# A change to a kernel

A Trainium2 kernel in raw Bass. Each change is traced through the code before it is run; then its result is given, and at the end why.

## The inputs

From the reference program:

~~~python
D_MODEL = 1024
BATCH = 1
SEQ = 256
DEPTH = 2
GRID_W = 64
CTX_LEN = 256
EPS = 1e-6
M_HEADS = 4
M_DH = D_MODEL // M_HEADS
M_WIDTH = M_HEADS * M_DH
M_CHUNK = 128
A_HEADS = 8
A_DH = D_MODEL // (2 * A_HEADS)
A_WIDTH = A_HEADS * 2 * A_DH
Q_BLOCK = 128
ROPE_BASE = 10000.0
H_WIDTH = D_MODEL
H_EMB = 33
H_FFN = 64
H_DECAY_MIN_PCT = 0.3
H_DECAY_MAX_PCT = 1.5
SHORT_CONV = 3
N_EXPERTS = 32
N_GROUPS = 4
TOPK_GROUPS = 1
TOP_K = 2
D_EXPERT = 512
MOE_BLOCK = 128
IN_SPLITS = (M_WIDTH, M_WIDTH, M_WIDTH, M_WIDTH, 4 * M_HEADS,
             A_WIDTH, A_WIDTH, A_WIDTH,
             H_WIDTH, H_WIDTH, H_WIDTH,
             3 * D_MODEL)
D_IN = sum(IN_SPLITS)
kernel_name = 'hybrid_mlstm_diffattn_hyena_moe_dit'
~~~

The reference program's inputs, by name, type and shape:

~~~text
x: float32 [1, 256, 1024]
c: float32 [1, 1024]
ctx: float32 [1, 256, 1024]
c_ctx: float32 [1024]
mod_w: float32 [2, 1024, 6144]
mod_b: float32 [2, 6144]
norm1_g: float32 [2, 1024]
norm2_g: float32 [2, 1024]
w_in: float32 [2, 1024, 13328]
merge_b: float32 [2, 3072]
m_conv_w: float32 [2, 3, 2048]
m_conv_b: float32 [2, 2048]
m_gate_b: float32 [2, 16]
m_norm_g: float32 [2, 256]
a_qnorm_g: float32 [2, 64]
a_knorm_g: float32 [2, 64]
a_lambda: float32 [2, 4, 64]
a_subln_g: float32 [2, 128]
h_conv_w: float32 [2, 3, 3072]
h_conv_b: float32 [2, 3072]
h_ffn_w1: float32 [2, 33, 64]
h_ffn_b1: float32 [2, 64]
h_ffn_w2: float32 [2, 64, 64]
h_ffn_b2: float32 [2, 64]
h_ffn_w3: float32 [2, 64, 2048]
h_freq: float32 [2, 64]
h_decay: float32 [2, 2048]
h_bias: float32 [2, 1024]
w_br_m: float32 [2, 1024, 1024]
w_br_a: float32 [2, 1024, 1024]
w_br_h: float32 [2, 1024, 1024]
w_out: float32 [2, 1024, 1024]
router_w: float32 [1024, 32]
router_b: float32 [32]
e_w1: float32 [2, 32, 1024, 512]
e_w3: float32 [2, 32, 1024, 512]
e_w2: float32 [2, 32, 512, 1024]
~~~

## The kernel

This version passes the check below. Parts that the changes do not touch are left out, as marked.

~~~python
import math
from contextlib import ExitStack, contextmanager
import numpy as np
import concourse.bass as bass
from concourse import mybir
P = 128
D = 1024
KC = D // P
SEQ = 256
NTOK = 2 * SEQ
DEPTH = 2
EPS = 1e-6
# ... lines 13 to 16 left out
H_EMB, H_FFN = 33, 64
# ... lines 18 to 34 left out
C_FREQ, C_FB1, C_FB2, C_GB = 213, 214, 215, 216
N_COLS = 217
# ... lines 37 to 48 left out
class Early:
# ... lines 50 to 52 left out
    def issue(self, sp, i, dst, src):
        sp.dma_start(dst, src).then_inc(self.sems[i], 16)
        self.counts[i] += 16
    def wait(self, eng, i):
        eng.wait_ge(self.sems[i], self.counts[i])
# ... lines 58 to 63 left out
class Transfers:
# ... lines 65 to 67 left out
    def issue(self, sp, i, dst, src):
        sp.dma_start(dst, src).then_inc(self.sems[i], 16)
        self.counts[i] += 16
    def wait(self, eng, i):
        eng.wait_ge(self.sems[i], self.counts[i])
class Chain:
    def __init__(self, eng, sem, base=0):
        self.eng, self.sem, self.base, self.n = eng, sem, base, 0
    def then(self, ins):
        ins.then_inc(self.sem, 1)
        self.n += 1
    def wait(self):
        self.eng.wait_ge(self.sem, self.base + self.n)
# ... lines 81 to 96 left out
    for _ in range(n):
# ... lines 98 to 100 left out
        last = pe.matmul(out, lhs(k), rhs(k), start=(k == 0), stop=(k == n - 1))
# ... lines 102 to 109 left out
def split_accumulate(pe, out, lhs, rhs, n, before=None):
# ... lines 111 to 116 left out
        last = pe.matmul(out, l_hi, r_lo, start=False, stop=(k == n - 1))
# ... lines 118 to 135 left out
def round_ahead(act, K, branch, ahead, part):
    s, raw, (hi, lo) = part_ahead(K, branch, part)
    act.wait_ge(K.early.sems[s], K.early.counts[s])
    round_off(act, hi, raw).then_inc(ahead.rounded, 1)
def split_ahead(v, K, branch, ahead, part):
    s, raw, (hi, lo) = part_ahead(K, branch, part)
    v.wait_ge(ahead.rounded, part + 1)
# ... lines 143 to 153 left out
        last = pe.matmul(out, w_hi[:, k, :], K.Hlo[:, k, t0:], start=False, stop=(k == KC - 1))
# ... lines 155 to 179 left out
def load_small(act, K):
    K.first.issue(act, 8, K.cols, K.A["d_cols"])
    K.first.issue(act, 0, K.f(163, KC * 2), K.A["cT"])
    for dst, src in filter_consts(K, 0)[2:4]:
        K.first.issue(act, 9, dst, src)
def load_first(sp, K):
    for dst, src in filter_consts(K, 0)[:2]:
        K.first.issue(sp, 12, dst, src)
    K.first.issue(sp, 5, K.X[:, :, :], K.A["xT"])
    for dst, src in filter_consts(K, 0)[4:6]:
        K.first.issue(sp, 7, dst, src)
    for u in range(3):
        K.first.issue(sp, 1 + u, *first_mod_tile(K, u))
    for dst, src in ((K.modb, K.A["d_modb"]), (K.ident, K.A["d_ident"])):
        K.first.issue(sp, 10, dst, src)
    K.first.issue(sp, 11, *filter_consts(K, 0)[6])
    K.first.issue(sp, 4, *first_mod_tile(K, 3))
def load_constants(sp, K):
# ... lines 198 to 200 left out
    for dst, src in constants:
        K.first.issue(sp, 6, dst, src)
def filter_consts(K, l):
    A = K.A
    return [(K.f(180, SEQ)[0:H_EMB, :], A["d_zT"]), (K.f(181, H_FFN)[0:H_EMB, :], A["d_fw1"][l]),
            (K.f(181.25, H_FFN)[0:H_FFN, :], A["d_fw2"][l]), (K.f(181.5, 2), A["d_negt"]),
# ... lines 207 to 212 stand in the diff
             "decay_done", "taps_made", "taps_summed", "rn_step", "spectra_done", "copied", "last_copied", "chain", "acts", "hidden", "x_squared", "x_paired", "x_summed", "rooted",
             "scaled", "act_shifted", "dve_shifted", "h_rounded", "h_split")
    with stage(nc, *names) as (consts_in, late_consts_in, ones_set, tanh_done, silu_done, modulated, rows_copied, mod_turned, mod_step, layer_done, sin_in, sin_done,
                               decay_done, taps_made, taps_summed, rn_step, spectra_done, copied, last_copied, chain, acts, hidden, x_squared, x_paired, x_summed, rooted,
# ... lines 217 to 232 stand in the diff
        sums = K.f(104, 2 * 2 * D).rearrange("p (t n) -> p t n", t=2)
# ... lines 234 to 244 stand in the diff
        @block.sync
        def _(sp):
            if first:
                load_first(sp, K)
            for s in range(2):
                K.early.issue(sp, s, *hyena_tile(K, l, s, s))
            if first:
                load_constants(sp, K)
            else:
                K.early.hand_over(sp, 3, consts_in)
                sp.sem_inc(late_consts_in, 16)
            if first:
                K.first.wait(sp, 6)
            if not first:
                sp.wait_ge(consts_in, 16)
                sp.wait_ge(late_consts_in, 16)
# ... lines 261 to 283 stand in the diff
            act.wait_ge(chain, delta_step)
            def keep(q):
                cs, ft, half = spectrum(q)
                act.wait_ge(spectra_done, q + 1)
                act.activation(K.spec[:, cs, ft, half * 512:half * 512 + 512], spectrum_bank(q), ACT.Copy).then_inc(copied, 1)
            def square_taps(d):
                act.wait_ge(taps_made, 4 + 4 * d)
                for tt in range(2):
                    c = slice((1 - d) * D, (2 - d) * D)
                    act.activation(taps2[:, tt, c], taps[:, tt, c], ACT.Square).then_inc(acts, 1)
            for m, (tt, n) in enumerate(pieces):
                if m >= 2:
# ... lines 296 to 301 stand in the diff
            act.activation(rstd, rstd, ACT.Exp, scale=-0.5).then_inc(rooted, 1)
            square_taps(1)
            act.wait_ge(rn_step, 3)
            for q in range(2):
                keep(q)
# ... lines 307 to 323 left out
            def round_granule(j):
                K.early.wait(act, 0)
# ... lines 326 to 344 left out
        def _(pe):
            def modulate(u):
                K.first.wait(pe, 1 + u)
# ... lines 348 to 358 left out
            def sum_squares(n):
                for k in range(n):
                    if n == KC:
                        pe.wait_ge(x_squared, k + 1)
                    last = pe.matmul(total, K.ones, K.H[:, k, :], start=(k == 0), stop=(k == n - 1))
                last.then_inc(x_summed, 1)
            def spectra(q):
                cs, ft, half = spectrum(q)
                if q >= 6:
                    pe.wait_ge(copied, q - 5)
                last = accumulate(pe, spectrum_bank(q), lambda t: K.dft[:, cs, t, ft * P:ft * P + P],
                                  lambda t: sums[:, t, cs * D + half * 512:cs * D + half * 512 + 512], 2)
                last.then_inc(spectra_done, 1)
            if first:
# ... lines 373 to 395 stand in the diff
                pe.wait_ge(x_paired, 1)
                sum_squares(KC // 2)
                for u in range(3):
                    modulate(u)
            pe.wait_ge(rn_step, 3)
            pe.wait_ge(rooted, 1)
            if first:
                K.first.wait(pe, 11)
            for q in range(2):
                spectra(q)
            if first:
                modulate(3)
                K.first.wait(pe, 10)
# ... lines 409 to 420 left out
        def _(v):
            ch = Chain(v, chain)
            def magnitudes():
                v.scalar_tensor_tensor(out=delta, in0=delta, scalar=-1.0, in1=delta, op0=ALU.mult, op1=ALU.max).then_inc(chain, 1)
            if first:
# ... lines 426 to 431 left out
                v.wait_ge(silu_done, 1)
                v.tensor_scalar(sil.rearrange("p k (s n) -> p (k s) n", s=2),
                                th.rearrange("p k (s a) -> p (k s) a", a=1).to_broadcast([P, 2 * KC, COPIES]), 0.5, None,
                                ALU.mult).then_inc(silu_done, 1)
# ... lines 436 to 464 stand in the diff
                v.wait_ge(x_squared, KC)
                v.tensor_tensor(K.H[:, 0:4, :], K.H[:, 0:4, :], K.H[:, 4:8, :], ALU.add).then_inc(x_paired, 1)
            for m, (tt, n) in enumerate(pieces):
                v.wait_ge(decay_done, m + 1)
                v.wait_ge(hidden, m + 1)
                v.tensor_tensor(taps[:, tt, n * 512:n * 512 + 512], K.ps[:, 2 + m % 4, :], decay[m % 2], ALU.mult).then_inc(taps_made, 1)
# ... lines 471 to 474 left out
            v.memset(taps[0:1, 0, D:2 * D], 0.0).then_inc(rn_step, 1)
            v.wait_ge(rn_step, 1)
            v.tensor_tensor(sums[:, :, 0:D], taps[:, :, 0:D], taps[:, :, D:2 * D], ALU.add).then_inc(rn_step, 1)
            v.tensor_tensor(sums[:, :, D:2 * D], taps[:, :, 0:D], taps[:, :, D:2 * D], ALU.subtract).then_inc(rn_step, 1)
# ... lines 479 to 484 left out
            v.tensor_tensor(taps2[:, 0, 0:D], taps2[:, 0, 0:D], taps2[:, 0, D:2 * D], ALU.add).then_inc(rn_step, 1)
            if first:
# ... lines 487 to 489 left out
                K.first.wait(v, 10)
# ... lines 491 to 493 left out
                for s in range(2):
                    v.scalar_tensor_tensor(out=K.gain[:, 0, 0, :, s], in0=K.mod[:, SC1:SC1 + KC, s], scalar=1.0,
                                           in1=K.cols[:, 0, C_N1:C_N1 + KC], op0=ALU.add, op1=ALU.mult).then_inc(mod_step, 1)
                v.wait_ge(mod_step, 5)
                v.wait_ge(ones_set, 3 + DEPTH)
# ... lines 499 to 526 left out
def stage_hyena(nc, K, l):
# ... lines 528 to 531 left out
    with stage(nc, *names) as (tile_in0, tile_in1, tile_used, projected, centred, convolved, z_ready, z_turned,
# ... lines 533 to 538 left out
        K.merge_ahead = ahead = Ahead(nc, f"merge{l}2")
# ... lines 540 to 561 left out
        def _(sp):
# ... lines 563 to 588 left out
            else:
                prefetch(sp, KC, load, lambda u: sp.wait_ge(w_split, u * 3 + 3), K.early, tile_in)
# ... lines 591 to 594 left out
        def _(pe):
# ... lines 596 to 603 left out
            def turn(u, s):
# ... lines 605 to 650 left out
        def _(act):
# ... lines 652 to 667 left out
            def centre(u, s, j):
# ... lines 669 to 675 left out
                act.activation(out, projection(j, s), ACT.Identity, scale=K.cols[:, l, bass.ds(col, 1)],
                               bias=K.cols[:, l, bass.ds(u + (C_HCB + 8 * j), 1)]).then_inc(centred, 1)
# ... lines 678 to 711 left out
        def _(v):
# ... lines 713 to 722 left out
            def convolve(ch, u, s, j):
                src, dst = seqs(projection(j, s)), seqs((x0[s], x1, vv)[j])
# ... lines 725 to 728 left out
                ch.wait()
# ... lines 730 to 735 left out
            def mix(ch, u, s):
# ... lines 737 to 744 left out
                ch.wait()
                v.tensor_tensor(yr, yr, tmp, ALU.subtract).then_inc(mixed, 1)
                v.tensor_tensor(yi, yi, tmp2, ALU.add).then_inc(mixed, 1)
            def output(ch, u, s):
# ... lines 749 to 752 left out
                ch.wait()
# ... lines 754 to 802 left out
def stage_merge(nc, K, l, branch, first):
# ... lines 804 to 806 left out
    with stage(nc, "tile_in0", "tile_in1", "cond_in", "cond_tanh", "cond_ready", "mod_in0", "mod_in1", "modulated", "mod_step", "first_rounded", "gate_split", "w_rounded", "w_split", "y_rounded", "y_split", "projected", "tanh_done", "gated",
# ... lines 808 to 813 left out
        K.mix_ahead = following = Ahead(nc, f"mix{l}{branch}")
# ... lines 815 to 900 left out
        def _(act):
# ... lines 902 to 929 left out
            K.early.wait(act, 0)
# ... lines 931 to 937 left out
            elif branch == 1:
                K.early.wait(act, 3)
# ... lines 940 to 948 left out
        def _(v):
# ... lines 950 to 1013 left out
            if (l, branch) in ((0, 0), (1, 1)):
# ... lines 1015 to 1021 left out
                for gl, half, sc, g in gains:
                    for st in streams:
                        v.scalar_tensor_tensor(out=K.gain[:, gl, half, :, st], in0=K.mod[:, 48 * gl + sc:48 * gl + sc + KC, st], scalar=1.0,
                                               in1=K.cols[:, gl, g:g + KC], op0=ALU.add, op1=ALU.mult).then_inc(mod_step, 1)
# ... lines 1026 to 1029 left out
def stage_out(nc, K, l):
    t0, ns = spans(l)
    nt = ns * SEQ
    with stage(nc, "tile_in0", "tile_in1", "projected", "added", "squared", "summed", "w_rounded", "w_split", "y_rounded",
# ... lines 1034 to 1042 left out
        def _(sp):
            def load(u, s):
                sp.dma_start(*out_tile(K, l, u, s)).then_inc(tile_in[s], 16)
            prefetch(sp, KC // 2, load, lambda u: sp.wait_ge(w_split, u + 1), K.early, tile_in)
# ... lines 1047 to 1054 left out
        def _(pe):
            pe.sem_inc(added, 4 * ns)
            for u in range(KC // 2):
# ... lines 1058 to 1060 left out
                for c in range(2):
                    pe.wait_ge(added, (u * 2 + c + 1) * ns)
# ... lines 1063 to 1120 left out
def stage_attention(nc, K, l):
# ... lines 1122 to 1130 left out
    with stage(nc, *names) as (consts_in, tile_in0, tile_in1, lam_step, lam_sum, q_projected, k_projected, v_projected,
# ... lines 1132 to 1136 left out
        K.merge_ahead = ahead = Ahead(nc, f"merge{l}1")
# ... lines 1138 to 1173 left out
        def _(pe):
# ... lines 1175 to 1221 left out
            def turn(u, n):
# ... lines 1223 to 1285 left out
        def _(act):
# ... lines 1287 to 1304 left out
            def square(u, j):
                act.wait_ge((q_projected, k_projected)[j], u + 1)
                act.activation(sq[j][:, starts[j]:], K.ps[:, j, starts[j]:], ACT.Square).then_inc(squared, 1)
# ... lines 1308 to 1386 left out
        def _(v):
            v.tensor_tensor(prod, K.lam4[:, l, 0:4:2], K.lam4[:, l, 1:4:2], ALU.mult).then_inc(lam_step, 1)
            v.tensor_scalar(gsub, K.cols[:, l, C_SUB:C_SUB + 1], 1.0 - lam_init, None, ALU.mult).then_inc(lam_step, 1)
# ... lines 1390 to 1410 left out
            def unit(u, s, first=False, then=True, last=False):
# ... lines 1412 to 1418 left out
                ch.wait()
# ... lines 1420 to 1422 left out
                ch.wait()
# ... lines 1424 to 1431 left out
                for n, (q0, keys) in enumerate(qtiles):
                    v.wait_ge(scored, u * nq + n + 1)
                    ch.then(v.tensor_reduce(st[:, n, 2, :], K.ps[:, 4:6, 0:keys], AX.X, ALU.max))
                    ch.wait()
# ... lines 1436 to 1440 left out
                    ch.wait()
# ... lines 1442 to 1447 left out
                    ch.wait()
# ... lines 1449 to 1467 left out
def stage_mlstm(nc, K, l):
# ... lines 1469 to 1476 left out
    with stage(nc, *names) as (raw_in0, raw_in1, w_rounded, w_split, qk_projected, centred, tapped, tanhed, qk_ready, v_projected,
# ... lines 1478 to 1488 left out
        first = [t0, t0, 0, 0]
# ... lines 1490 to 1494 left out
        K.merge_ahead = ahead = Ahead(nc, f"merge{l}0")
# ... lines 1496 to 1508 left out
        banks = [K.ps[:, 4, :], K.ps[:, 5, :], K.ps[:, 6, :], K.ps[:, 6, :]]
# ... lines 1510 to 1533 left out
        def _(pe):
# ... lines 1535 to 1593 left out
            def mix(h):
                for n, (t, d) in enumerate(outs):
# ... lines 1596 to 1599 left out
                    src = sources(t, d)
                    bank = K.ps[:, 4 + n % 4, 0:257]
                    accumulate(pe, bank, lambda i: W[d][:, src[i], t * P:t * P + P], lambda i: V[:, src[i], :],
                               len(src)).then_inc(summed, 1)
            def turn(h):
# ... lines 1605 to 1634 left out
        def _(act):
# ... lines 1636 to 1649 left out
            def prepare(h):
                def centre(j):
# ... lines 1652 to 1655 left out
                    act.activation(qk[j][:, j % 2, first[j]:], K.ps[:, j, first[j]:], ACT.Identity,
                                   scale=K.cols[:, l, bass.ds(col, 1)],
                                   bias=K.cols[:, l, bass.ds(h * 2 + (C_MCB + 8 * (j // 2) + j % 2), 1)]).then_inc(centred, 1)
# ... lines 1659 to 1743 left out
        def _(v):
# ... lines 1745 to 1754 left out
            def gate_scans():
                v.wait_ge(gates_ahead.done, 1)
                v.tensor_scalar(g, K.ps[:, GATE_BANK, :], K.cols[:, l, C_GB:C_GB + 1], None, ALU.add).then_inc(biased, 1)
# ... lines 1758 to 1782 left out
            def prepare(h, which):
                for j in which:
# ... lines 1785 to 1788 left out
                    src = K.ps[:, j, first[j]:].rearrange("p (s t) -> p s t", s=n)
# ... lines 1790 to 1818 left out
            def weights(h):
# ... lines 1820 to 1829 left out
                def bound(n):
# ... lines 1831 to 1907 left out
def expert_tiles(K, l, e, s):
    up = lambda kib: K.f(kib, KC * D_EXP).rearrange("p (k f) -> p k f", k=KC)
    down = lambda kib: K.f(kib, 4 * D).rearrange("p (f d) -> p f d", f=4)
# ... lines 1911 to 1913 left out
def stage_moe(nc, K, l):
# ... lines 1915 to 1919 left out
    S = SLOT // 2
    HF = D_EXP // 2
    OVER_STEP = 4
    over_steps = -(-((A - 1) // (S + 1)) // OVER_STEP)
    n_over = over_steps * OVER_STEP
    names = ("rooted", "scaled", "normed", "v_normed", "h_split", "slots_ready", "rows_made", "rows_copied", "diags", "w_ready", "pt_ready", "y_rounded", "y_split", "consts_in", "logits", "logits_copied", "logits_turned", "exped", "routed", "counted", "h_turned",
             "h_copied", "onehot", "gathered", "sorted_", "starts_turned", "starts_ready",
# ... lines 1927 to 1939 stand in the diff
        w2_in = [w2_in0, w2_in1]
        w1, w3, w2 = ([expert_tiles(K, l, 0, s)[i][0] for s in range(2)] for i in range(3))
        xg = [K.f(16 + 2 * s, KC * S).rearrange("p (k t) -> p k t", k=KC) for s in range(2)]
        th = [K.f(20 + s, HF) for s in range(2)]
        part, g = K.f(22, HF), K.f(23, HF)
        gT = [K.f(24 + s, HF).rearrange("p (j h t) -> p j h t", j=2, h=2) for s in range(2)]
        y = [K.f(26 + 2 * s, D // 2) for s in range(2)]
# ... lines 1947 to 1962 left out
        def block_of(blocks, q):
            return next(m for m, b in enumerate(blocks + group) if b[0] + (len(blocks) - sum(x[2] for x in blocks) if m >= len(blocks) else 0) == q)
# ... lines 1965 to 1991 left out
        def refill_direct(sp, k, s, freed=None, parts=range(3)):
            for i in parts:
# ... lines 1994 to 1998 left out
                elif isinstance(k, int) and k + 2 == N_EXP - 1:
                    dst, src = expert_tiles(K, l, k + 2, s)[2]
                    for f, landed in ((0, w2_in[s]), (2, w2_rest)):
                        sp.dma_start(dst[:, f:f + 2, :], src[:, f:f + 2, :]).then_inc(landed, 16)
# ... lines 2003 to 2084 left out
        def seat(v, k, s):
            slot = slot_at[:, bass.ds(k, 1)]
            if not (isinstance(k, int) and k < 2):
                v.wait_ge(combined, k - 1)
# ... lines 2089 to 2103 left out
        with nc.Block() as block:
# ... lines 2105 to 2112 left out
            turns = first_turns + early_turns + late_turns
# ... lines 2114 to 2157 left out
            def _(pe):
                keep_busy(pe, K, 3, 3 if ns == 2 else 2)
                pe.wait_ge(consts_in, 16)
                def turn(n):
# ... lines 2162 to 2214 left out
                def gather_early():
                    pe.wait_ge(early_marked, 1)
                    for d in range(KC):
# ... lines 2218 to 2221 left out
                        if d % 4 == 3:
                            last.then_inc(early_made, 1)
                if direct:
                    gather_early()
                    pe.wait_ge(early_copied, 2)
# ... lines 2227 to 2252 left out
            def _(act):
                act.activation(rstd, total, ACT.Ln, scale=1.0 / D, bias=K.eps).then_inc(rooted, 1)
# ... lines 2255 to 2264 left out
                def rounded(ns_):
                    for m in ns_:
                        act.wait_ge(h_turned, m + 1)
                        i, d = place(turns[m])
                        act.activation(h_hi[:, i, d], turn_bank(turns[m]), ACT.Copy).then_inc(h_copied, 1)
# ... lines 2270 to 2279 left out
                if direct:
                    act.preload_act_table(ACT.Exp)
                    both_xg = K.f(16, 2 * KC * S).rearrange("p (s k t) -> p k s t", s=2, k=KC)
                    for m in range(2):
                        act.wait_ge(early_made, m + 1)
                        act.activation(both_xg[:, 4 * m:4 * m + 4], K.ps[:, 2 + m, :].rearrange("p (k s t) -> p k s t", k=4, s=2),
                                       ACT.Copy).then_inc(early_copied, 1)
# ... lines 2287 to 2299 left out
            def _(v):
                ch = Chain(v, chain)
                def do(ins):
                    ch.then(ins)
                    ch.wait()
# ... lines 2305 to 2313 left out
                def rest(n):
                    v.wait_ge(h_copied, turns.index(n) + 1)
# ... lines 2316 to 2338 left out
                ch.wait()
# ... lines 2340 to 2356 left out
                ch.wait()
# ... lines 2358 to 2361 left out
                if direct:
                    within = counts[:, 0:T * 32].rearrange("p (t e) -> p t e", e=32)[:, :, 0:2]
                    do(v.scalar_tensor_tensor(out=early_rank, in0=within, scalar=1.0, in1=both[:, :, 0:2], op0=ALU.add, op1=ALU.mult))
                    v.tensor_tensor(early_oh.rearrange("p t (s n) -> p t s n", s=2),
                                    slot_iota[:, 1:S + 1].rearrange("p (a b n) -> p a b n", a=1, b=1).to_broadcast([P, T, 2, S]),
                                    early_rank.rearrange("p t (s a) -> p t s a", a=1).to_broadcast([P, T, 2, S]),
                                    ALU.is_equal).then_inc(early_marked, 1)
# ... lines 2369 to 2503 left out
        if direct:
            LAST, OPEN = 8, 2
            FIRST = N_EXP - LAST
            with nc.Block() as block:
                number = lambda eng: eng.value_load(ints[0:1, OVER_N:OVER_N + 1], min_val=0, max_val=n_over)
                @block.sync
                def _(sp):
# ... lines 2511 to 2520 left out
                    with sp.Fori(0, over_steps) as i:
                        with sp.If(n > i * OVER_STEP):
                            for b in (i * OVER_STEP + j for j in range(OVER_STEP)):
                                e = sp.value_load(ints[0:1, bass.ds(b + OVER_E, 1)], min_val=0, max_val=N_EXP - 1)
                                for (dst, src), used, landed in zip(expert_tiles(K, l, e, 0), (o_half, o_up, o_down), (o_in1, o_in3, o_in2)):
                                    sp.wait_ge(used, b + 1)
                                    sp.dma_start(dst, src).then_inc(landed, 16)
# ... lines 2528 to 2531 left out
                    for j in range(KC // 2):
                        sp.wait_ge(added, 2 * j + 2)
                        sp.dma_start(K.A["outT"][:, 2 * j:2 * j + 2, :], K.X[:, 2 * j:2 * j + 2, SEQ:]).then_inc(result_out, 16)
                    sp.wait_ge(result_out, KC // 2 * 16)
                @block.tensor
                def _(pe):
# ... lines 2538 to 2545 left out
                    def expert(k, s, first=False):
                        pe.wait_ge(taken, k + 1)
                        raise_both(pe, k, s)
                        if first:
                            pe.wait_ge(y_split, 1)
                            combine(0, begin=True).then_inc(combined, 1)
                        pe.wait_ge(y_split, k)
                        combine(1 - s).then_inc(combined, 1)
                        turn_one(pe, k)
                        lower_whole(pe, k, s)
                    def finish(k, s, end=False):
                        pe.wait_ge(y_split, k + 1)
                        combine(s, end=end).then_inc(combined, 1)
# ... lines 2559 to 2567 left out
                    with pe.Fori(0, over_steps) as i:
                        with pe.If(n > i * OVER_STEP):
                            for b in (i * OVER_STEP + j for j in range(OVER_STEP)):
# ... lines 2571 to 2582 left out
                                pe.wait_ge(o_split, b + 1)
                                combine(0).then_inc(o_combined, 1)
                    for m in range(LAST):
# ... lines 2586 to 2591 left out
                        if k == N_EXP - 1:
# ... lines 2593 to 2595 left out
                            pe.wait_ge(w2_rest, 16)
# ... lines 2597 to 2601 left out
                def _(act):
                    def weighed(k, s):
                        act.wait_ge(down_done, k + 1)
                        act.wait_ge(pt_ready, k + 1)
                        if not (isinstance(k, int) and k < 2):
                            act.wait_ge(combined, k - 1)
# ... lines 2608 to 2622 left out
                    act.wait_ge(combined, FIRST)
                    with act.Fori(0, over_steps) as i:
                        with act.If(n > i * OVER_STEP):
                            for b in (i * OVER_STEP + j for j in range(OVER_STEP)):
# ... lines 2627 to 2632 left out
                                act.wait_ge(o_placed, b + 1)
                                act.wait_ge(o_combined, b + 1)
                                act.activation(y_hi[0], lowered(b), ACT.Copy, scale=w_slot[0]).then_inc(o_rounded, 1)
                    act.wait_ge(o_combined, n + 1)
# ... lines 2637 to 2639 left out
                def _(v):
# ... lines 2641 to 2675 left out
                    v.wait_ge(combined, FIRST)
                    n = number(v)
                    v.sem_inc(o_step, 1)
                    v.sem_inc(o_combined, 1)
                    with v.Fori(0, over_steps) as i:
                        with v.If(n > i * OVER_STEP):
                            for b in (i * OVER_STEP + j for j in range(OVER_STEP)):
# ... lines 2683 to 2686 left out
                                v.wait_ge(o_combined, b + 1)
                                weigh(v, 0, slot).then_inc(o_placed, 1)
# ... lines 2689 to 2695 left out
                                v.wait_ge(o_placed, b + 1)
                                v.wait_ge(o_rounded, b + 1)
                                mark(v, 0, slot).then_inc(o_stored, 1)
                                v.wait_ge(o_stored, b + 1)
                                v.scalar_tensor_tensor(out=y_lo[0], in0=lowered(b), scalar=w_slot[0], in1=y_hi[0].bitcast(F32),
                                                       op0=ALU.mult, op1=ALU.subtract).then_inc(o_split, 1)
                    for m in range(2):
                        take(FIRST + m, m)
                    v.wait_ge(o_combined, n + 1)
# ... lines 2705 to 2707 left out
                    v.wait_ge(combined, N_EXP)
                    for d in range(KC):
                        v.scalar_tensor_tensor(out=K.X[:, d, SEQ:], in0=total_of(d), scalar=K.mod[:, 48 * l + G2 + d, 1:2],
                                               in1=K.X[:, d, SEQ:], op0=ALU.mult, op1=ALU.add).then_inc(added, 1)
                    v.wait_ge(added, KC)
# ... lines 2713 to 2719 left out
        with nc.Block() as block:
            number = lambda eng: eng.value_load(ints[0:1, OVER_N:OVER_N + 1], min_val=0, max_val=n_over)
            @block.sync
            def _(sp):
                def refill(p, s, k, block, freed=None):
                    e = sp.value_load(ints[0:1, bass.ds(block + EXPERT, 1)], min_val=0, max_val=N_EXP - 1) if EXTRAS else p + 2
                    for i, sem in enumerate((half_up, up, down_done)):
# ... lines 2727 to 2747 left out
                with sp.Fori(0, over_steps) as i:
                    with sp.If(n > i * OVER_STEP):
                        for b in (i * OVER_STEP + j for j in range(OVER_STEP)):
                            e = sp.value_load(ints[0:1, bass.ds(b + OVER_E, 1)], min_val=0, max_val=N_EXP - 1)
                            for (dst, src), used, landed in zip(expert_tiles(K, l, e, 0), (o_half, o_up, o_down), (o_in1, o_in3, o_in2)):
                                sp.wait_ge(used, b + 1)
                                sp.dma_start(dst, src).then_inc(landed, 16)
# ... lines 2755 to 2866 left out
            def _(v):
# ... lines 2868 to 2947 left out
                with v.Fori(0, over_steps) as i:
                    with v.If(n > i * OVER_STEP):
                        for b in (i * OVER_STEP + j for j in range(OVER_STEP)):
# ... lines 2951 to 2954 left out
                            v.scalar_tensor_tensor(out=part, in0=th[0], scalar=1.0, in1=K.ps[:, 0, 0:HF], op0=ALU.add,
# ... lines 2956 to 2958 left out
                            v.scalar_tensor_tensor(out=g, in0=part, scalar=0.5, in1=K.ps[:, 1, 0:HF], op0=ALU.mult,
                                                   op1=ALU.mult).then_inc(o_gated, 1)
                            v.wait_ge(o_back, b + 2)
                            v.wait_ge(o_stored, b + 1)
                            keep(v, 0, r).then_inc(o_stored, 1)
                last_blocks(n)
                v.wait_ge(stored, BLOCKS + 2)
# ... lines 2966 to 2977 stand in the diff
                    v.tensor_scalar(pt[:, c, :], rows[:, 0, :], slot_of[:, c:c + 1], None, ALU.is_equal).then_inc(combine_step, 1)
# ... lines 2979 to 2984 stand in the diff
                        at = slice(n % 2 * 512, n % 2 * 512 + 512)
# ... lines 2986 to 2992 stand in the diff
                                               scalar=K.mod[:, 48 * l + G2 + d, q:q + 1], in1=K.X[:, d, q * SEQ:q * SEQ + SEQ],
                                               op0=ALU.mult, op1=ALU.add).then_inc(added, 1)
                v.wait_ge(added, KC * ns)
            @block.tensor
            def _(pe):
                def turn(c):
                    for hf in range(2):
# ... lines 3000 to 3004 left out
                        last.then_inc(y_turned, 1)
                def products(c, d):
                    out = K.ps[:, 2 + d % banks, 0:nt]
                    for n, y in enumerate((y_hi, y_lo)):
                        last = pe.matmul(out, y[:, c, d * P:d * P + P], pt[:, c, :], start=(c == n == 0), stop=(c == SC - 1 and n == 1))
                    if c == SC - 1:
                        last.then_inc(combined, 1)
                turn(0)
                for c in range(SC):
                    if c + 1 < SC:
                        turn(c + 1)
                    pe.wait_ge(pt_ready, c + 1)
# ... lines 3017 to 3023 stand in the diff
            @block.scalar
            def _(act):
                for n in range(2 * SC):
                    act.wait_ge(y_turned, n + 1)
# ... lines 3028 to 3033 stand in the diff
    with ExitStack() as ctx:
        sb = lambda n, s, d=F32: ctx.enter_context(nc.sbuf_tensor(n, s, d))
        arena_at = -(-nc.sbuf_base // 32) * 32
        low, high = sb("low_arena", [P, CUT * 256]), sb("high_arena", [P, (200 - CUT) * 256])
        rounded = {}
        def place(kib, n):
            at = int(kib * 256)
            assert at + n <= CUT * 256 or at >= CUT * 256, (kib, n)
            return low[:, at:at + n] if at < CUT * 256 else high[:, at - CUT * 256:at - CUT * 256 + n]
        def rounded_at(kib, n):
            if (kib, n) not in rounded:
                rounded[kib, n] = nc.alloc_sbuf_tensor_at(f"rounded_{kib}_{n}", [P, n], F32R, offset=arena_at + kib * 1024)
            return rounded[kib, n][:, :]
        K.f, K.r = place, rounded_at
        K.i = lambda kib, n: place(kib, n).bitcast(I32)
        K.ring = lambda s, n=3072: place(64 + 12 * s, n)
        chunked = lambda kib: K.f(kib, KC * NTOK).rearrange("p (k t) -> p k t", k=KC)
        K.X, K.H, K.Y, K.YB = chunked(0), chunked(16), chunked(32), chunked(48)
        K.dft = K.f(172, 4 * 2 * SEQ).rearrange("p (c t n) -> p c t n", c=4, t=2)
        K.spec = K.f(180, 2 * 2 * D).rearrange("p (c f n) -> p c f n", c=2, f=2)
        K.neg_m = K.f(132, 8 * NTOK).rearrange("p (r t) -> p r t", r=8)
        K.gate_cols = K.f(148, 2 * 4 * 36).rearrange("p (j t r) -> p j t r", j=2, t=4)
        K.masks = K.f(150, 2 * 2 * SEQ).rearrange("p (d b t) -> p d b t", d=2, b=2)
        K.hs = K.f(154, 4 * D).rearrange("p (t h c) -> p t h c", t=4, h=M_HEADS)
        K.og = K.YB
        K.Hhi, K.Hlo = (K.r(kib, KC * NTOK).rearrange("p (k t) -> p k t", k=KC) for kib in (16, 88))
# ... lines 3060 to 3064 left out
        before = sb("before", [P, P]); K.before = before[:, :]
        iota = sb("iota", [P, 32]); K.iota = iota[:, :]
        cols = sb("cols", [P, DEPTH * N_COLS]); K.cols = cols[:, :].rearrange("p (l n) -> p l n", l=DEPTH)
# ... lines 3068 to 3077 left out
        ps = ctx.enter_context(nc.psum_tensor("ps", [P, 8, 512], F32))
        K.ps = ps[:, :, :]
        K.early = Early(nc, 4)
        K.first = Transfers(nc, "first_in", 13)
# ... lines 3082 to 3130 left out
def lay_out(inp):
# ... lines 3132 to 3142 left out
    cols = np.zeros((DEPTH, P, N_COLS), f)
# ... lines 3144 to 3160 left out
        for row, src in ((0, 0), (32, 8), (64, 4), (96, 12)):
# ... lines 3162 to 3204 left out
~~~

## The check

Each version is built for the chip and then run in the instruction-level simulator with its race detector on. The run must end, and the outputs must be finite and agree with the reference within bounds. A version can fail by a data race, a semaphore race, a deadlock, NaN or inf, wrong values, a read of memory that it has not written, or a refusal by the build. The simulator fills memory that was never written with NaN and refuses most reads of bytes that still belong to an earlier tile.

## Change 1, to the kernel above

~~~diff
--- before.py
+++ after.py
@@ -207,6 +207,36 @@
             (K.f(182, 2 * D), A["d_fw3"][l]),
             (K.f(190, 2 * D), A["d_delta"][l]),
             (K.dft, A["d_dft"])]
+SINE_SHELF = ((120, 121, 122, 123, 124, 125), (168, 169, 170, 170, 171, 169))
+def sine_scratch(K, kibs):
+    arg, turns, hid, fix = (K.f(kibs[i], SEQ)[0:H_FFN, :] for i in (0, 2, 3, 5))
+    return arg, K.i(kibs[1], SEQ)[0:H_FFN, :], turns, hid, K.f(kibs[4], P), fix
+def sine_argument(v, ch, K, l, i, src, scratch, part):
+    arg, turns_i, turns, _, _, fix = scratch
+    two_pi_hi = 6.28125
+    two_pi_lo = 2 * math.pi - two_pi_hi
+    def fold(op, bound, turn):
+        ch.then(v.tensor_scalar(fix, arg, bound, turn, op, ALU.mult))
+        ch.wait()
+        ch.then(v.tensor_tensor(arg, arg, fix, ALU.add))
+        ch.wait()
+    if part == 0:
+        ch.then(v.tensor_scalar(arg, src, K.cols[0:H_FFN, l, (C_FB1, C_FB2)[i]:(C_FB1, C_FB2)[i] + 1],
+                                K.cols[0:H_FFN, l, C_FREQ:C_FREQ + 1], ALU.add, ALU.mult))
+        ch.wait()
+        ch.then(v.tensor_scalar(turns_i, arg, 1.0 / (2 * math.pi), None, ALU.mult))
+        ch.wait()
+    elif part == 1:
+        ch.then(v.tensor_copy(turns, turns_i))
+        ch.wait()
+        for piece in (two_pi_hi, two_pi_lo):
+            ch.then(v.scalar_tensor_tensor(out=arg, in0=turns, scalar=-piece, in1=arg, op0=ALU.mult, op1=ALU.add))
+            ch.wait()
+    elif part == 2:
+        fold(ALU.is_gt, math.pi, -2 * math.pi)
+    else:
+        fold(ALU.is_lt, -math.pi, 2 * math.pi)
+        return v.tensor_scalar(arg, arg, 3.1415925, -3.1415925, ALU.min, ALU.max)
 def stage_norm_filter(nc, K, l):
     first = l == 0
     names = ("consts_in", "late_consts_in", "ones_set", "tanh_done", "silu_done", "modulated", "rows_copied", "mod_turned", "mod_step", "layer_done", "sin_in", "sin_done",
@@ -217,16 +247,12 @@
                                scaled, act_shifted, dve_shifted, h_rounded, h_split), nc.Block() as block:
         raw = K.YB
         zT, w1, w2, neg_t, _, delta, _ = (dst for dst, _ in filter_consts(K, l))
-        delta_step = 19 if first else 10
+        delta_step = 19 if first else 1
         total = K.ps[:, 7, :]
         rstd = K.f(198, NTOK)
-        arg = K.f(120, SEQ)[0:H_FFN, :]
-        turns_i = K.i(121, SEQ)[0:H_FFN, :]
-        turns = K.f(122, SEQ)[0:H_FFN, :]
-        hid = K.f(123, SEQ)[0:H_FFN, :]
-        hid_all, w3_all = K.f(124, P), K.f(182, 2 * D)
+        scratch = arg, _, _, hid, hid_all, _ = sine_scratch(K, SINE_SHELF[l])
+        w3_all = K.f(182, 2 * D)
         row_tile = lambda tt: slice(tt * H_FFN, tt * H_FFN + H_FFN)
-        fix = K.f(125, SEQ)[0:H_FFN, :]
         decay = [K.f(126, 512), K.f(128, 512)]
         taps = K.f(130, 2 * 2 * D).rearrange("p (t n) -> p t n", t=2)
         taps2 = K.f(146, 2 * 2 * D).rearrange("p (t n) -> p t n", t=2)
@@ -234,11 +260,9 @@
         pieces = [(tt, n) for n in (2, 3, 0, 1) for tt in range(2)]
         spectrum = lambda q: (q // 4, q // 2 % 2, q % 2)
         spectrum_bank = lambda q: K.ps[:, (1, 2, 3, 4, 5, 7)[q % 6], :]
-        two_pi_hi = 6.28125
         cT, th = (K.f(kib, KC * 2).rearrange("p (k s) -> p k s", s=2) for kib in (163, 163.25))
         sil = K.f(164, KC * 2 * COPIES).rearrange("p (k n) -> p k n", k=KC)
         rows = K.f(166, 512)
-        two_pi_lo = 2 * math.pi - two_pi_hi
         K.mix_ahead = following = Ahead(nc, f"hyena{l}")
         granule = lambda j: K.ring(0).rearrange("p (j k c) -> p j k c", j=3, k=KC)[:, j]
         first_granule = lambda j: halves(K, 124 + 8 * j, 128 + 8 * j, KC * P, KC)
@@ -261,23 +285,22 @@
             clear_left(sp)
         @block.scalar
         def _(act):
-            def square():
-                for k in range(KC):
+            def square(ks):
+                for k in ks:
                     act.activation(K.H[:, k, :], K.X[:, k, :], ACT.Square).then_inc(x_squared, 1)
             if first:
                 load_small(act, K)
                 K.first.wait(act, 0)
                 act.activation(th, cT, ACT.Tanh, scale=0.5).then_inc(tanh_done, 1)
+                act.wait_ge(sin_in, 1)
+                act.activation(hid, arg, ACT.Sin).then_inc(sin_done, 1)
+                K.first.wait(act, 5)
+                square(range(KC))
+                act.wait_ge(sin_in, 2)
+                for tt in range(2):
+                    act.activation(hid_all[row_tile(tt), :], arg[:, tt * P:tt * P + P], ACT.Sin).then_inc(sin_done, 1)
             else:
-                square()
-            act.wait_ge(sin_in, 1)
-            act.activation(hid, arg, ACT.Sin).then_inc(sin_done, 1)
-            if first:
-                K.first.wait(act, 5)
-                square()
-            act.wait_ge(sin_in, 2)
-            for tt in range(2):
-                act.activation(hid_all[row_tile(tt), :], arg[:, tt * P:tt * P + P], ACT.Sin).then_inc(sin_done, 1)
+                square(range(4))
             act.preload_act_table_set(LN_EXP)
             if first:
                 K.first.wait(act, 9)
@@ -296,6 +319,8 @@
                     act.wait_ge(taps_made, m - 1)
                 act.activation(decay[m % 2], delta[:, n * 512:n * 512 + 512], ACT.Exp, scale=neg_t[:, tt:tt + 1]).then_inc(decay_done, 1)
             square_taps(0)
+            if not first:
+                square(range(4, KC))
             act.wait_ge(x_summed, 1)
             act.activation(rstd, total, ACT.Ln, scale=1.0 / D, bias=K.eps).then_inc(rooted, 1)
             act.wait_ge(rooted, 1)
@@ -373,23 +398,22 @@
                 K.first.wait(pe, 12)
             else:
                 pe.wait_ge(consts_in, 16)
-            pe.matmul(K.ps[0:H_FFN, 0, 0:SEQ], w1, zT, start=True, stop=True).then_inc(layer_done, 1)
-            if not first:
-                sum_squares(KC)
             if first:
+                pe.matmul(K.ps[0:H_FFN, 0, 0:SEQ], w1, zT, start=True, stop=True).then_inc(layer_done, 1)
                 K.first.wait(pe, 9)
-            pe.wait_ge(sin_done, 1)
-            pe.matmul(K.ps[0:H_FFN, 1, 0:SEQ], w2, hid, start=True, stop=True).then_inc(layer_done, 1)
-            if first:
+                pe.wait_ge(sin_done, 1)
+                pe.matmul(K.ps[0:H_FFN, 1, 0:SEQ], w2, hid, start=True, stop=True).then_inc(layer_done, 1)
                 K.first.wait(pe, 7)
+                pe.wait_ge(sin_done, 3)
             else:
                 pe.wait_ge(late_consts_in, 16)
-            pe.wait_ge(sin_done, 3)
             for m, (tt, n) in enumerate(pieces):
                 if m >= 4:
                     pe.wait_ge(taps_made, m - 3)
                 pe.matmul(K.ps[:, 2 + m % 4, :], hid_all[row_tile(tt), :], w3_all[row_tile(tt), n * 512:n * 512 + 512],
                           start=True, stop=True).then_inc(hidden, 1)
+            if not first:
+                sum_squares(KC)
             if first:
                 pe.wait_ge(silu_done, 2)
                 pe.wait_ge(ones_set, 2)
@@ -436,29 +460,16 @@
                 K.first.wait(v, 8)
                 for n in range(DEPTH):
                     v.tensor_scalar(K.half_mb[:, n, :], K.cols[:, n, C_MB:C_MB + 24], 0.5, None, ALU.mult).then_inc(ones_set, 1)
-            for i, b in enumerate((C_FB1, C_FB2)):
+            for i in range(2) if first else ():
                 v.wait_ge(layer_done, i + 1)
-                ch.then(v.tensor_scalar(arg, K.ps[0:H_FFN, i, 0:SEQ], K.cols[0:H_FFN, l, b:b + 1],
-                                        K.cols[0:H_FFN, l, C_FREQ:C_FREQ + 1], ALU.add, ALU.mult))
-                ch.wait()
-                ch.then(v.tensor_scalar(turns_i, arg, 1.0 / (2 * math.pi), None, ALU.mult))
-                ch.wait()
-                ch.then(v.tensor_copy(turns, turns_i))
-                ch.wait()
-                for part in (two_pi_hi, two_pi_lo):
-                    ch.then(v.scalar_tensor_tensor(out=arg, in0=turns, scalar=-part, in1=arg, op0=ALU.mult, op1=ALU.add))
-                    ch.wait()
-                for op, bound, turn in ((ALU.is_gt, math.pi, -2 * math.pi), (ALU.is_lt, -math.pi, 2 * math.pi)):
-                    ch.then(v.tensor_scalar(fix, arg, bound, turn, op, ALU.mult))
-                    ch.wait()
-                    ch.then(v.tensor_tensor(arg, arg, fix, ALU.add))
-                    ch.wait()
-                v.tensor_scalar(arg, arg, 3.1415925, -3.1415925, ALU.min, ALU.max).then_inc(sin_in, 1)
+                for part in range(4):
+                    last = sine_argument(v, ch, K, l, i, K.ps[0:H_FFN, i, 0:SEQ], scratch, part)
+                last.then_inc(sin_in, 1)
                 if i == 0:
-                    if not first:
-                        magnitudes()
-                        ch.n += 1
                     v.wait_ge(sin_done, 1)
+            if not first:
+                v.wait_ge(late_consts_in, 16)
+                magnitudes()
             if first:
                 K.first.wait(v, 7)
                 magnitudes()
@@ -1927,13 +1938,13 @@
              "o_in1", "o_in3", "o_in2", "o_taken", "o_half", "o_up", "o_tanh", "o_step", "o_gated", "o_turned", "o_copied", "o_down", "o_out", "o_back", "o_stored",
              "up_in0", "up_in1", "up_in2", "up_in3", "w2_in0", "w2_in1",
              "taken", "half_up", "up", "tanh_done", "gate_step", "gated", "g_turned", "g_copied", "down_done", "y_out", "y_back", "stored",
-             "y_turned", "combined", "added", "combine_step", "chain", "o_placed", "o_rounded", "o_split", "o_combined", "result_out", "w2_rest", "early_marked", "early_made", "early_copied")
+             "y_turned", "combined", "added", "combine_step", "chain", "o_placed", "o_rounded", "o_split", "o_combined", "result_out", "w2_rest", "early_marked", "early_made", "early_copied", "layer_done", "sin_in", "sin_done", "sine_chain")
     with stage(nc, *names) as (rooted, scaled, normed, v_normed, h_split, slots_ready, rows_made, rows_copied, diags, w_ready, pt_ready, y_rounded, y_split, consts_in, logits, logits_copied, logits_turned, exped, routed, counted, h_turned,
                                h_copied, onehot, gathered, sorted_, starts_turned, starts_ready,
                                o_in1, o_in3, o_in2, o_taken, o_half, o_up, o_tanh, o_step, o_gated, o_turned, o_copied, o_down, o_out, o_back, o_stored,
                                up_in0, up_in1, up_in2, up_in3, w2_in0, w2_in1,
                                taken, half_up, up, tanh_done, gate_step, gated, g_turned, g_copied, down_done, y_out, y_back, stored,
-                               y_turned, combined, added, combine_step, chain, o_placed, o_rounded, o_split, o_combined, result_out, w2_rest, early_marked, early_made, early_copied):
+                               y_turned, combined, added, combine_step, chain, o_placed, o_rounded, o_split, o_combined, result_out, w2_rest, early_marked, early_made, early_copied, layer_done, sin_in, sin_done, sine_chain):
         direct = ns == 1
         slot_at, over_at, place_of = (K.f(88 + 0.25 * i, n) for i, n in enumerate((N_EXP, 16, 1)))
         up_in = [[up_in0, up_in1], [up_in2, up_in3]]
@@ -2966,12 +2977,14 @@
         with nc.Block() as block:
             y_hi, y_lo = (K.r(kib, SC * D).rearrange("p (c d) -> p c d", c=SC) for kib in (104, 136))
             pt = K.r(32, SC * nt).rearrange("p (c t) -> p c t", c=SC)
-            banks = 6
+            banks = 5
+            scratch = arg, _, _, hid, hid_all, _ = sine_scratch(K, SINE_SHELF[l + 1])
+            zT, w1, w2, _, _, _, _ = (dst for dst, _ in filter_consts(K, l + 1))
+            layer = lambda i: K.ps[0:H_FFN, 7, i * SEQ:i * SEQ + SEQ]
             @block.sync
             def _(sp):
-                if l + 1 < DEPTH:
-                    for dst, src in filter_consts(K, l + 1):
-                        K.early.issue(sp, 3, dst, src)
+                for n, (dst, src) in enumerate(filter_consts(K, l + 1)):
+                    K.early.issue(sp, 2 if n < 3 else 3, dst, src)
             @block.vector
             def _(v):
                 def place(c):
@@ -2979,6 +2992,7 @@
                     v.wait_ge(combine_step, c + 1)
                     v.scalar_tensor_tensor(out=pt[:, c, :], in0=rows[:, 1, :], scalar=slot_of[:, c:c + 1], in1=pt[:, c, :].bitcast(F32),
                                            op0=ALU.is_equal, op1=ALU.add).then_inc(pt_ready, 1)
+                sine = Chain(v, sine_chain)
                 for c in range(SC):
                     place(c)
                     for n in (2 * c, 2 * c + 1):
@@ -2986,7 +3000,17 @@
                         v.wait_ge(y_rounded, n + 1)
                         v.scalar_tensor_tensor(out=y_lo[:, c, at], in0=K.ps[:, n % 2, :], scalar=w_slot[:, c:c + 1], in1=y_hi[:, c, at].bitcast(F32),
                                                op0=ALU.mult, op1=ALU.subtract).then_inc(y_split, 1)
+                    if 3 <= c < 7:
+                        if c == 3:
+                            v.wait_ge(layer_done, 1)
+                        last = sine_argument(v, sine, K, l + 1, 0, layer(0), scratch, c - 3)
+                last.then_inc(sin_in, 1)
                 for d in range(KC):
+                    if d == KC - 2:
+                        v.wait_ge(layer_done, 2)
+                        for piece in range(4):
+                            last = sine_argument(v, sine, K, l + 1, 1, layer(1), scratch, piece)
+                        last.then_inc(sin_in, 1)
                     v.wait_ge(combined, d + 1)
                     for q in range(2 - ns, 2):
                         v.scalar_tensor_tensor(out=K.X[:, d, q * SEQ:q * SEQ + SEQ], in0=K.ps[:, 2 + d % banks, q * SEQ - t0:q * SEQ - t0 + SEQ],
@@ -3017,7 +3041,13 @@
                     pe.wait_ge(y_split, 2 * c + 2)
                     for d in range(banks):
                         products(c, d)
+                    if c == 2:
+                        K.early.wait(pe, 2)
+                        pe.matmul(layer(0), w1, zT, start=True, stop=True).then_inc(layer_done, 1)
                 for d in range(banks, KC):
+                    if d == banks + 1:
+                        pe.wait_ge(sin_done, 1)
+                        pe.matmul(layer(1), w2, hid, start=True, stop=True).then_inc(layer_done, 1)
                     pe.wait_ge(added, (d - banks + 1) * ns)
                     for c in range(SC):
                         products(c, d)
@@ -3028,6 +3058,12 @@
                     act.wait_ge(w_ready, SC)
                     act.activation(y_hi[:, n // 2, n % 2 * 512:n % 2 * 512 + 512], K.ps[:, n % 2, :], ACT.Copy,
                                    scale=w_slot[:, n // 2:n // 2 + 1]).then_inc(y_rounded, 1)
+                act.wait_ge(sin_in, 1)
+                act.activation(hid, arg, ACT.Sin).then_inc(sin_done, 1)
+                act.wait_ge(sin_in, 2)
+                for tt in range(2):
+                    act.activation(hid_all[tt * H_FFN:tt * H_FFN + H_FFN, :], arg[:, tt * P:tt * P + P], ACT.Sin).then_inc(sin_done, 1)
+                act.wait_ge(sin_done, 3)
 def build(nc, A):
     K = Core(A)
     LEFT.clear()
~~~

### Trace

1. Hunks in order.
   - Filter helpers: adds `SINE_SHELF`, `sine_scratch`, `sine_argument`. The shelves are KiB 120-125 for l=0 and 168-171 for l=1.
   - Norm stage setup: `delta_step` goes from 10 to 1 for l=1, and scratch comes from the shelf.
   - Norm ACT: the sines stay only for `first`. For l=1 the squares split into 0-3 and, after `square_taps(0)`, 4-7.
   - Norm PE: both layer matmuls only for `first`. For l=1 `sum_squares(KC)` follows the eight tap matmuls.
   - Norm DVE: the sine loop only for `first`. For l=1 `magnitudes()` follows a wait on `late_consts_in`.
   - MoE names: adds `layer_done`, `sin_in`, `sin_done`, `sine_chain`.
   - MoE last block: `banks` goes from 6 to 5, PSUM bank 7 holds `layer(i)`, and constants are split over early semaphores 2 and 3. DVE, PE and ACT get sine work.

2. Does the helper compute the same function? Part 0 makes the biased, scaled argument and integer turns. Part 1 copies turns and subtracts two pieces. Part 2 folds above pi, part 3 folds below -pi and returns the clamp. Chain steps are 2+3+2+2 = 9, each followed by `ch.wait()`. Constants match the removed code. For l=0 two rounds give 18, then `magnitudes()` makes 19, equal to `delta_step`.

3. For l=1 the chain gets only the `magnitudes()` increment, so ACT's `act.wait_ge(chain, delta_step)` with 1 is met exactly then. The removed `ch.n += 1` kept the second round's counts right. That round is gone for l=1, and any later use of `ch` would be in unprinted lines. For l=0 `ch.n` stays at 18 beside a semaphore at 19 in either version.

4. Who orders the `delta` read? DVE waits for `late_consts_in` 16, raised by SP after `K.early.hand_over(sp, 3, consts_in)`. Delta is item 5 of `filter_consts`, issued on early 3 since n=5 is not below 3. `neg_t` is n=3, also on early 3, so ACT gets it through `chain`. The body of `hand_over` is left out; PE already relied on this pair for `w3_all`.

5. Shelf overlaps for l=1, each SEQ piece being 1 KiB: `arg` 168, `turns_i` and `fix` 169, `turns` and `hid` 170, `hid_all` 171 to 171.5. Can `fix` destroy live `turns_i`? Its one reader is `tensor_copy` in part 1, followed by `ch.wait()`, while `fix` begins in part 2. Can `hid` destroy `turns`? ACT writes it after `sin_in` 1, carried by the clamp, behind waits for both turn reads. In round two, `turns` is rewritten while PE might read `hid`; `v.wait_ge(layer_done, 2)` places the completed matmul before it. The same wait covers ACT's read of `arg`, since PE waited for `sin_done` 1 first.

6. Space against the combine buffers: y_hi at 104 and y_lo at 136 are spaced 32 KiB. With SC = 8 each is 8*1024*4 = 32 KiB, so y_lo ends at 168 exactly. `pt` is 32-48. `K.dft` starts at 172. The shelf fits between 168 and 172. The places of `rows`, `slot_of` and `w_slot` are not printed. In the next norm stage the printed buffers (sums 104-120, decay 126-130, taps 130-146, taps2 146-162, dft 172 on) miss `hid_all`.

7. PE's first new matmul at c=2: `K.early.wait(pe, 2)` uses counts already raised by the sync body, which stands first. It covers zT, w1 and w2, the only constants used. Any other users of early 2 would be unprinted; the count is cumulative, so older increments would be included.

8. Deadlock in the c loop? At c=2 PE does `turn(3)`, then waits for `pt_ready` 3 and `y_split` 6, all from DVE trips up to 2. The matmul raises `layer_done` to 1. DVE at c=3 has finished y_split 7 and 8, from y_turned 7 and 8 of `turn(3)`, before waiting for `layer_done` 1. PE never needs DVE trip 3 first. Trips c=3,4,5 return None, c=6 returns the clamp, and c=7 leaves `last` alone. `last.then_inc(sin_in, 1)` thus attaches to the completed c=6 value. The attachment comes after later instructions were built, but it names that instruction object, and the increment belongs to it.

9. The d loop with 5 banks: d=0..4 use banks 2..6. d=5 reuses bank 2 after `added` 2, d=6 bank 3 after 4, d=7 bank 4 after 6, each the evacuation of d-5 with ns=2. At d=6 PE waits for `sin_done` 1. ACT reaches that Sin after its 16 rounded copies, and these need only `turn` work already issued and `w_ready` SC, raised in the block before. DVE does d=0..5, where d=5 needs `combined` 6, produced before PE's d=6 stop. Then `layer_done` 2 arrives, DVE clamps and raises `sin_in` 2, and goes on to d=6. PE's d=6 needs added 4, already reached. No cycle.

10. Bank 7: layer(0) uses columns 0-255, layer(1) 256-511, partitions 0-63. The Trainium skill's PSUM page says a starting matmul clears has_written bits over bank and quadrant, not data, and that two engines must not access the same bank and quadrant together. DVE reads layer(0) in part 0, before `sin_in` 1, before `sin_done` 1, before the second matmul. DVE reads layer(1) only after `layer_done` 2. Both groups are single matmuls, so cleared bits cost nothing. Products no longer reach bank 7.

11. ACT tail: `hid_all` rows 0-63 and 64-127 are both written, with sin_done 2 and 3, and `act.wait_ge(sin_done, 3)` holds ACT until they land. The norm stage's PE reads them afterwards in another block. `arg` is next touched by nobody in the printed code.

12. Norm stage l=1 order: ACT squares 0-3, waits for `chain` 1, makes decays. PE's m=4 waits for taps_made 1, which needs decay 1 and hidden 1, both available. m=7 waits for taps_made 4. ACT's `square_taps(0)` waits for taps_made 4, and the squares 4-7 after it raise `x_squared` to 8. PE then sums into bank 7, and ACT takes `x_summed` 1. DVE's `v.wait_ge(x_squared, KC)` sits beside `x_paired`, indented under a condition; PE waits for `x_paired` only for `first`. If it applied to l=1, it would hold the taps while ACT waited for them. The pairing would also spoil an eight-chunk sum, so the old l=1 code could not have used it.

13. Does the index `SINE_SHELF[l + 1]` overflow at l=1? For `direct` (ns == 1) the earlier block already writes outT and waits for `result_out`. An exit must lie in unprinted lines 2713-2719; this rests on the structure. Rebinding `w1` and `w2` happens after the expert blocks have closed. Four more semaphores bring the MoE list to 78, beside 17 early and first ones.

14. Weighing: no fault is established. The riskiest new access is DVE's second-round write over `arg`, `turns` and `hid`, closed by `v.wait_ge(layer_done, 2)` behind PE's `sin_done` wait. Remaining doubt sits in unprinted placement near 168 KiB, any other use of early 2 and the direct exit. The forecast is a pass.

Verdict before the run: it passes the check (chance of passing: 85 in 100).

### Result

The version passed the check. It also gave the right result on a Trainium2 chip.

## Why change 1 passed

A near version failed with a data race:

~~~text
RaceCondition: Single-core race (core 0)
WRITE(high_arena) without proper synchronization with prior op WRITE(high_arena) that updates early_in3 to 128, but this WRITE only waited on early_in3 >= 64. The prior op is SDMA packets on HWDGE queue of SP (qSPDynamicHW) engines 0,1,2,3,4,5,6,7,8,9,10,11,12,13,14,15 (#231 on engine 0).
Prior Instruction I-12437 :  SP DMACopy out=[dt.float32@high_arena_set+17408:[[24576, 128], [1, 2048]]] in=[dt.float32@in_d_dft_set:[[2048, 128], [1, 2048]]] queue=qSPDynamicHW mode=Copy oob_is_err=True cce_op=AluOpType.bypass single_packet=False ant_dge_precooked=True  update:S[early_in3]+=16
[cut]
~~~

From that version to this one:

~~~diff
--- before.py
+++ after.py
@@ -208,8 +208,8 @@
             (K.f(190, 2 * D), A["d_delta"][l]),
             (K.dft, A["d_dft"])]
-def sine_scratch(K, kib):
-    arg, turns, hid, fix = (K.f(kib + i, SEQ)[0:H_FFN, :] for i in (0, 2, 3, 5))
-    return arg, K.i(kib + 1, SEQ)[0:H_FFN, :], turns, hid, K.f(kib + 4, P), fix
-SINE_SHELF = (120, 170)
+SINE_SHELF = ((120, 121, 122, 123, 124, 125), (168, 169, 170, 170, 171, 169))
+def sine_scratch(K, kibs):
+    arg, turns, hid, fix = (K.f(kibs[i], SEQ)[0:H_FFN, :] for i in (0, 2, 3, 5))
+    return arg, K.i(kibs[1], SEQ)[0:H_FFN, :], turns, hid, K.f(kibs[4], P), fix
 def sine_argument(v, ch, K, l, i, src, scratch, part):
     arg, turns_i, turns, _, _, fix = scratch
~~~

The place that could most easily break is where the early sine scratch for the next layer sits. The combine block's SP queue loads all seven filter constants while DVE and ACT compute the sine. `K.dft` starts at 172 and holds 2048 floats, so it covers 172 to 180 KiB.

The near version put the shelf at 170. Its `turns`, `hid`, `hid_all` and `fix` then stood at 172, 173, 174 and 175, inside the DMA's destination. The message names that DMA by `in_d_dft_set`. Its offset of 17408 floats is 68 KiB into an arena of 96 KiB per partition that ends at 200, which is 172. The DMA takes `early_in3` to 128. The four constants on that semaphore add 64, so a writer that had seen only 64 was not ordered behind it. The second write is cut from the message. It is likely the `tensor_copy` into `turns`, the first scratch write at or above 172.

Here `(168, 169, 170, 170, 171, 169)` ends at 171.5 and misses the table. The two shared slots hold by order: `fix` is written after `turns_i` is copied and waited for, and `hid` after both reads of `turns`. The deciding rule, from the message, is that a write over a DMA's destination must be synchronized with that DMA's completion, here `early_in3` at 128.

The trace in hindsight. The forecast was right. Step 6 decided it: "`K.dft` starts at 172. The shelf fits between 168 and 172". Step 5 closed the two shared slots. The recounts hold: 9 chain steps per round, y_lo ending at 168, `layer_done` and `sin_in` each reaching 2, and 78 MoE semaphores. Step 14 named the round-two rewrite as the riskiest access and left the in-flight `K.dft` load unmentioned, although the near version broke there. Steps 4, 6, 7 and 13 rested on left-out lines: the body of `hand_over`, the value of SC and the places of `rows`, `slot_of` and `w_slot`, any other users of early 2, and the direct exit. The pass settles these doubts for the simulator, and the chip run gave the right result.

To carry over. When scratch is moved into an earlier stage that also prefetches constants, add up the end of each scratch piece against every DMA destination in flight there. Where pieces share a slot, find the completed read that precedes each rewrite.
